# A change to a kernel

A Trainium2 kernel in raw Bass. Each change is traced through the code before it is run; then its result is given, and at the end why.

## The inputs

From the reference program:

~~~python
D_MODEL = 1024
BATCH = 1
SEQ = 1024
DEPTH = 1
HEAD_DIM = 64
NSA_HEADS = 8
NSA_KV_HEADS = 2
NSA_GROUP = NSA_HEADS // NSA_KV_HEADS
CMP_LEN = 32
CMP_STRIDE = 16
CMP_HIDDEN = 256
SEL_BLOCK = 64
SEL_TOPN = 16
NSA_WINDOW = 512
SEL_QBLK = 64
FORCE_SCORE = 1e4
DIL_PAIRS = ((128, 1), (512, 4), (2048, 16))
N_DIL_GROUPS = 3
DIL_HEADS_PER_GROUP = 4
DIL_HEADS = N_DIL_GROUPS * DIL_HEADS_PER_GROUP
QBLK = 128
NUM_BUCKETS = 32
REL_MAX_DIST = 2048
N_BIAS_HEADS = NSA_HEADS + DIL_HEADS
N_EXPERT_GROUPS = 4
EXPERTS_PER_GROUP = 8
N_EXPERTS = N_EXPERT_GROUPS * EXPERTS_PER_GROUP
TOPK_IN_GROUP = 2
D_EXPERT = 512
MOE_ROW_BLOCK = 256
RMS_EPS = 1e-6
NSA_Q_W = NSA_HEADS * HEAD_DIM
NSA_KV_W = 3 * 2 * NSA_KV_HEADS * HEAD_DIM
NSA_GATE_W = 3 * NSA_HEADS
DIL_QKV_W = 3 * DIL_HEADS * HEAD_DIM
MERGE_W = 2 * D_MODEL
IN_W = NSA_Q_W + NSA_KV_W + NSA_GATE_W + DIL_QKV_W + MERGE_W
NSA_OUT_W = NSA_HEADS * HEAD_DIM
DIL_OUT_W = DIL_HEADS_PER_GROUP * HEAD_DIM
def setup_inputs(seed: int = 0) -> dict:
    key = jax.random.key(seed)
    ks = jax.random.split(key, 24)
    def nrm(k, shape, s):
        return jax.random.normal(k, shape, jnp.float32) * s
    return {
        "x": nrm(ks[0], (BATCH, SEQ, D_MODEL), 1.0),
        "c": nrm(ks[1], (BATCH, D_MODEL), 1.0),
        "rel_bias": nrm(ks[2], (NUM_BUCKETS, N_BIAS_HEADS), 0.2),
        "ada_w": nrm(ks[3], (DEPTH, D_MODEL, 6 * D_MODEL), D_MODEL ** -0.5),
        "ada_b": nrm(ks[4], (DEPTH, 6 * D_MODEL), 0.01),
        "norm1": 1.0 + nrm(ks[5], (DEPTH, D_MODEL), 0.02),
        "norm2": 1.0 + nrm(ks[6], (DEPTH, D_MODEL), 0.02),
        "w_in": nrm(ks[7], (DEPTH, D_MODEL, IN_W), D_MODEL ** -0.5),
        "cmp_pos": nrm(ks[8], (DEPTH, 2, CMP_LEN, HEAD_DIM), 0.1),
        "cmp_w1": nrm(ks[9], (DEPTH, 2, CMP_LEN * HEAD_DIM, CMP_HIDDEN), (CMP_LEN * HEAD_DIM) ** -0.5),
        "cmp_w2": nrm(ks[10], (DEPTH, 2, CMP_HIDDEN, HEAD_DIM), CMP_HIDDEN ** -0.5),
        "w_up_nsa": nrm(ks[11], (DEPTH, NSA_OUT_W, D_MODEL), NSA_OUT_W ** -0.5),
        "w_up_dil": nrm(ks[12], (DEPTH, DIL_OUT_W, D_MODEL), DIL_OUT_W ** -0.5),
        "w_o": nrm(ks[13], (DEPTH, D_MODEL, D_MODEL), D_MODEL ** -0.5),
        "router_wg": nrm(ks[14], (DEPTH, D_MODEL, N_EXPERT_GROUPS), D_MODEL ** -0.5),
        "router_bg": nrm(ks[15], (DEPTH, N_EXPERT_GROUPS), 0.01),
        "router_we": nrm(ks[16], (DEPTH, D_MODEL, N_EXPERTS), D_MODEL ** -0.5),
        "router_be": nrm(ks[17], (DEPTH, N_EXPERTS), 0.01),
        "exp_w1": nrm(ks[18], (DEPTH, N_EXPERTS, D_MODEL, D_EXPERT), D_MODEL ** -0.5),
        "exp_w3": nrm(ks[19], (DEPTH, N_EXPERTS, D_MODEL, D_EXPERT), D_MODEL ** -0.5),
        "exp_w2": nrm(ks[20], (DEPTH, N_EXPERTS, D_EXPERT, D_MODEL), D_EXPERT ** -0.5),
        "norm_f": 1.0 + nrm(ks[21], (D_MODEL,), 0.02),
    }
def setup_inputs(seed=0):
    import zlib
    import numpy as np
    out = dict(_drawn_inputs(seed))
    spreads = {}
    factors = {'norm1': 2.962,
     'router_bg': 60.8,
     'router_be': 13.49,
     'norm_f': 7.519,
     'norm2': 2.945,
     'cmp_pos': 3.398}
    for name, (base, spread) in spreads.items():
        noise = np.random.default_rng([zlib.crc32(name.encode()), seed]).standard_normal(out[name].shape)
        drawn = base * np.exp(spread * noise) if base else spread * noise
        out[name] = __import__('jax').numpy.asarray(drawn.astype(out[name].dtype))
    for name, factor in factors.items():
        out[name] = (out[name] * factor).astype(out[name].dtype)
    return out
~~~

## The kernel

This version passes the check below. Parts that the changes do not touch are left out, as marked.

~~~python
from contextlib import ExitStack
import numpy as np
import concourse.bass as bass
from concourse import mybir
ALU = mybir.AluOpType
ACT = mybir.ActivationFunctionType
F32 = mybir.dt.float32
I32 = mybir.dt.int32
U32 = mybir.dt.uint32
AX = mybir.AxisListType.X
P = 128
BANK = 512
D = 1024
KD = D // P
S = 1024
NT = S // P
DH = 64
NSA_H, NSA_KV = 8, 2
DIL_G, DIL_H = 3, 4
HEADS = NSA_H + DIL_G * DIL_H
BUCKETS = 32
NSA_WIN = 512
WIN_TILES = NSA_WIN // P + 1
CMP_LEN, CMP_STRIDE, CMP_HID = 32, 16, 256
NC = (S - CMP_LEN) // CMP_STRIDE + 1
LP = CMP_LEN // 2
# ... lines 27 to 35 left out
FLOOR = 1.0e20
# ... lines 37 to 45 left out
R_Q, R_CK, R_CV, R_SK, R_WK, R_DQ = 0, 512, 640, 768, 896, 1024
# ... lines 47 to 93 left out
    def __init__(self, sem):
        self.sem, self.n = sem, 0
# ... lines 96 to 101 left out
class Core:
    def __init__(self, nc, ctx, args):
        self.nc, self.ctx, self.stage, self.stage_sems = nc, ctx, ctx, []
        (self.x, self.c, self.rel_bias, self.ada_w, self.ada_b, self.norm1, self.norm2, self.w_in, self.cmp_pos,
         self.cmp_w1, self.cmp_w2, self.w_up_nsa, self.w_up_dil, self.w_o, self.router_wg, self.router_bg,
         self.router_we, self.router_be, self.exp_w1, self.exp_w3, self.exp_w2, self.norm_f, self.c_small,
         self.c_onehot, self.out) = (args[name] for name in INPUTS + ("c_small", "c_onehot", "out"))
        self.psum = ctx.enter_context(nc.psum_tensor("psum", [P, 8, BANK], F32))
        self.const = self.sbuf(ctx, "const", [P, K_W])
        self.ident = self.const[:, K_ID:K_ID + P]
        self.vecT = self.sbuf(ctx, "vecT", [P, 104])
        self.cond = self.sbuf(ctx, "cond", [P, KD])
        self.mod = self.sbuf(ctx, "mod", [P, MODS])
        self.modA = self.sbuf(ctx, "modA", [P, 2, KD])
        dram = lambda name, shape, dt=F32: nc.dram_tensor(name, shape, dt).ap()
        self.d_bias = dram("d_bias", (HEADS, BIASW))
        self.d_sel = dram("d_sel", (NSA_H, P, S))
        self.d_win = dram("d_win", (NSA_H, P, WIN_TILES * P))
        self.d_cmp = dram("d_cmp", (NSA_H, P, 120))
        self.d_dtab = dram("d_dtab", (DIL_G, DIL_H, P, 2 * P))
        self.d_qk = dram("d_qk", (R_ALL, S))
        self.d_dil = dram("d_dil", (DIL_G, S, DIL_H, DH + 2))
        self.d_xn = dram("d_xn", (S, D))
        self.d_y = dram("d_y", (MAXBLK * P, D))
    def sbuf(self, ctx, name, shape, dt=F32):
        return ctx.enter_context(self.nc.sbuf_tensor("sb_" + name, shape, dt))
    def sem(self, name):
        sem = self.stage.enter_context(self.nc.semaphore(name))
# ... lines 130 to 146 left out
def settle(eng, passed):
    eng.sem_inc(passed, 1)
# ... lines 149 to 151 left out
def mod_products(eng, k, ada, slot, acc, count, before, passed=None):
# ... lines 153 to 162 left out
        mm = pe.matmul(k.psum[:, bank, j:j + 1], acc[:, j * P:(j + 1) * P], k.const[:, K_ONE:K_ONE + 1],
                       start=True, stop=True)
    mm.then_inc(done, 1)
def stage_condition_and_norm(k, hT):
    nc = k.nc
    with ExitStack() as mem:
        k.stage = mem
        sb = lambda n, s, d=F32: k.sbuf(mem, "a_" + n, s, d)
# ... lines 171 to 210 left out
        def _(act):
# ... lines 212 to 235 left out
            for kk in range(5, KD):
                act.activation(hT[:, kk, :], hT[:, kk, :], ACT.Identity, scale=k.modA[:, 0, kk:kk + 1],
                               bias=k.mod[:, kk:kk + 1]).then_inc(s_out, 1)
        @block.vector
        def _(dve):
            dve.wait_ge(s_vecps, 1)
            dve.tensor_copy(k.vecT[:, :], k.psum[:, 0, 0:104]).then_inc(s_vecT, 1)
            for i in range(4):
                two = slice(2 * i, 2 * i + 2)
# ... lines 245 to 271 left out
        def _(pe):
# ... lines 273 to 275 left out
            for c in range(2 * NT):
                t, half = divmod(c, 2)
# ... lines 278 to 301 left out
def dilated_tokens(group, slot):
    if group == 0:
        return lambda h: h[:, slot * P:(slot + 1) * P]
    if group == 1:
        r, b = divmod(slot, 2)
        return lambda h: h[:, 512 * b + r:512 * b + r + 509:4]
    return lambda h: h[:, slot:slot + 8 * (P - 1) + 1:8]
# ... lines 309 to 321 left out
def stage_projections(k, hT, vS, vD, gates, w1c, w2c, s_cw):
    nc = k.nc
    with ExitStack() as mem:
        k.stage = mem
        sb = lambda n, s, d=F32: k.sbuf(mem, "b_" + n, s, d)
        wq = [sb(f"wq{i}", [P, KD, P]) for i in range(2)]
        stage = [sb(f"stage{i}", [P, 2, BANK]) for i in range(2)]
# ... lines 329 to 361 left out
        def _(act):
# ... lines 363 to 365 left out
            for run, (col, gap, row, n, scale) in enumerate(RUNS):
# ... lines 367 to 376 left out
                with act.Fori(0, n) as i:
                    g = i + pairs_before[run]
                    for s in range(2):
# ... lines 380 to 385 left out
                        act.dma_start(k.d_qk[bass.ds(i * (2 * P) + (row + P * s), P), :],
                                      stage[s][:, :, :].rearrange("p a b -> p (a b)")).then_inc(s_store[s], 16)
            for n, (s, t) in enumerate(vjobs):
                if n % 2 == 0:
# ... lines 390 to 393 left out
                    act.copy(dst, k.psum[:, 4 + n % 4, 0:256].rearrange("p (h d) -> p h d", d=DH)).then_inc(s_va, 1)
# ... lines 395 to 417 left out
        def _(pe):
            pe.sem_inc(s_h1, 2)
            for run, (col, gap, row, n, scale) in enumerate(RUNS):
                with pe.Fori(0, n) as i:
                    g = i + pairs_before[run]
                    for s in range(2):
                        pe.wait_ge(s_w[s], 16 * g + 16)
                        for half in range(2):
                            pe.wait_ge(s_evd if half else s_eva, 2 * g + (s + 1))
# ... lines 427 to 430 left out
                            mm.then_inc(s_h1 if half else s_h0, 1)
# ... lines 432 to 442 left out
def stage_compress(k, w1c, w2c, s_cw, kc, vc):
    nc = k.nc
    with ExitStack() as mem:
        k.stage = mem
        sb = lambda n, s, d=F32: k.sbuf(mem, "c_" + n, s, d)
# ... lines 448 to 455 left out
        def _(sp):
            for kv in range(2):
                src = k.d_qk[R_CK + P * kv:R_CK + P * (kv + 1), :].rearrange("(h d) t -> d h t", d=DH)
                sp.dma_start(kT2[0:DH, kv], src).then_inc(s_k[kv], 16)
                sp.dma_start(kT2[DH:P, kv, :, 0:S - 1], src[:, :, 1:S]).then_inc(s_k[kv], 16)
        def blocks(eng, kv, done):
            eng.wait_ge(s_k[kv], 32)
            for lp in range(LP):
                src = kT2[:, kv, :, 2 * lp:2 * lp + CMP_STRIDE * (NC - 1) + 1:CMP_STRIDE]
                dst = blk[:, kv, lp, :].rearrange("p (h c) -> p h c", h=NSA_KV)
                col = 72 + LP * kv + lp
                eng.tensor_scalar(dst, src, k.vecT[:, col:col + 1], None, ALU.add).then_inc(done, 1)
        @block.gpsimd
        def _(pool):
            pool.memset(kc[:, :, :], 0.0).then_inc(s_zero, 1)
            pool.memset(vc[:, :, :], 0.0).then_inc(s_zero, 1)
            pool.wait_ge(s_zero, 2)
            pool.memset(vc[0:NC, :, DH:DH + 1], 1.0).then_inc(s_zero, 1)
            blocks(pool, 1, s_blk1)
        @block.vector
        def _(dve):
# ... lines 477 to 479 left out
            for x in range(2):
                dve.tensor_copy(kc[DH * x:DH * (x + 1), x, :], k.psum[0:DH, 4, 0:NSA_KV * NC]).then_inc(s_out, 1)
# ... lines 482 to 485 left out
        def _(act):
            for kv in range(2):
                for hc in range(2):
                    act.wait_ge(s_h, 2 * kv + hc + 1)
                    act.activation(act1[:, kv, hc, :], k.psum[:, 2 * kv + hc, 0:NSA_KV * NC], ACT.Gelu_apprx_tanh
                                   ).then_inc(s_gelu, 1)
        @block.tensor
        def _(pe):
            pe.wait_ge(s_cw, 64)
            for kv in range(2):
                pe.wait_ge(s_blk1 if kv else s_blk0, LP)
                for hc in range(2):
                    for lp in range(LP):
                        mm = pe.matmul(k.psum[:, 2 * kv + hc, 0:NSA_KV * NC], w1c[:, kv, lp, hc * P:(hc + 1) * P],
# ... lines 500 to 502 left out
            for hc in range(2):
                mm = pe.matmul(k.psum[0:DH, 4, 0:NSA_KV * NC], w2c[:, 0, hc, :], act1[:, 0, hc, :],
# ... lines 505 to 507 left out
            for h in range(NSA_KV):
                for hc in range(2):
                    mm = pe.matmul(k.psum[0:NC, 5, h * DH:(h + 1) * DH], act1[:, 1, hc, h * NC:(h + 1) * NC],
                                   w2c[:, 1, hc, :], start=(hc == 0), stop=(hc == 1))
# ... lines 512 to 537 stand in the diff
    with ExitStack() as mem:
        k.stage = mem
        sb = lambda n, s, d=F32: k.sbuf(mem, "d_" + n, s, d)
        PAIRS = NSA_H // 2
        keys = sb("keys", [P, 2, NSA_KV, S])
        b_sel, b_win, b_cmp = ([[sb(f"b_{n}{i}{x}", [P, w]) for x in range(2)] for i in range(2)]
                               for n, w in (("sel", S), ("win", WIN_TILES * P), ("cmp", 120)))
        probs = [[sb(f"probs{i}{x}", [P, S]) for x in range(2)] for i in range(3)]
        pcmp = [[sb(f"pcmp{i}{x}", [P, P]) for x in range(2)] for i in range(2)]
        turned = [sb(f"turned{i}", [P, BANK]) for i in range(TURNED)]
        nmax = sb("nmax", [P, 16])
# ... lines 549 to 551 left out
        zero = sb("zero", [P, BANK])
        s_keys, s_passed, s_clear, s_fill = (k.sem("d_" + n) for n in ("keys", "passed", "cleared", "fill"))
        s_q = [k.sem(f"d_q{i}") for i in range(PAIRS)]
        s_b = [k.sem(f"d_bias{i}") for i in range(2)]
        (s_scores, s_biased, s_probs, s_turned, s_cact, s_cdve, s_summed, s_small, s_scaled, s_added, s_fin) = (
            k.sem("d_" + n) for n in ("scores", "biased", "probs", "turned", "copied_act", "copied_dve", "summed",
# ... lines 558 to 588 stand in the diff
            for br, row in ((0, R_SK), (1, R_WK)):
                for x in range(2):
                    sp.dma_start(keys[DH * x:DH * (x + 1), br, :, :],
                                 k.d_qk[row:row + P, :].rearrange("(h d) t -> d h t", d=DH)).then_inc(s_keys, 16)
# ... lines 593 to 599 stand in the diff
                    sp.dma_start(b_win[i % 2][x][:, :], k.d_win[h]).then_inc(s_b[i % 2], 16)
                    sp.dma_start(b_cmp[i % 2][x][:, 0:119], k.d_cmp[h][:, 0:119]).then_inc(s_b[i % 2], 16)
                if i + 1 < PAIRS:
                    sp.dma_start(q[:, i + 1, :], k.d_qk[R_Q + P * (i + 1):R_Q + P * (i + 2), :]).then_inc(s_q[i + 1], 16)
        @block.tensor
        def _(pe):
# ... lines 606 to 693 stand in the diff
                    dve.reciprocal(inv, den).then_inc(s_small, 1)
                    dve.wait_ge(s_small, 3 * u + 2)
                    gate = gates[:, t, :].rearrange("p (g h) -> p h g", g=3)[:, 2 * i:2 * i + 2, :]
                    dve.tensor_tensor(coef.rearrange("p (x g) -> p x g", x=2), inv.rearrange("p (x g) -> p x g", x=2),
                                      gate, ALU.mult).then_inc(s_small, 1)
                    dve.wait_ge(s_small, 3 * u + 3)
                    if u >= 2:
# ... lines 701 to 715 stand in the diff
                for x in range(2):
                    pool.memset(pcmp[i][x][:, :], 0.0).then_inc(s_clear, 1)
            pool.memset(zero[:, :], 0.0).then_inc(s_clear, 1)
            pool.wait_ge(s_clear, 5)
            first = 2 * S // P
# ... lines 721 to 727 stand in the diff
                pool.wait_ge(s_added, 2 * u + 1)
                pool.tensor_tensor(o_nsa[:, t, 2 * DH * i:2 * DH * (i + 1)].rearrange("p (x d) -> p x d", x=2),
                                   psums[u % 2][:, :, :], parts[u % 2][:, :, 2, :], ALU.add).then_inc(s_added, 1)
            pool.wait_ge(s_fill, 16)
def stage_dilated(k, vD, spare):
    nc = k.nc
    with ExitStack() as mem:
        k.stage = mem
        sb = lambda n, s, d=F32: k.sbuf(mem, "e_" + n, s, d)
        SETS = DIL_G * DIL_H // 2
        q = [spare[:, n, :] for n in range(SETS)]
# ... lines 739 to 745 stand in the diff
            k.sem("e_" + n) for n in ("passed", "scores", "biased", "probs", "turned", "copied_act", "copied_dve",
# ... lines 747 to 773 stand in the diff
            for n, (i, g) in enumerate(sets):
                r = DIL_H * DH * g + P * i
                sp.dma_start(q[n][:, :], k.d_qk[R_DQ + r:R_DQ + r + P, :]).then_inc(s_in[n], 16)
                sp.dma_start(keys[n][:, :], k.d_qk[R_DK + r:R_DK + r + P, :]).then_inc(s_in[n], 16)
                w = 2 * P if g < 2 else P
                sp.dma_start(bias[n][:, :, 0:w], k.d_dtab[g, 2 * i:2 * i + 2].rearrange("h p w -> p h w")[:, :, 0:w]
                             ).then_inc(s_in[n], 16)
            for n, (i, g) in enumerate(sets):
                sp.wait_ge(s_staged, NT // 2 * (n + 1))
                st = stage[n][:, :, :, :].rearrange("p t x c -> p t (x c)")
                rows = k.d_dil[g, :, 2 * i:2 * i + 2, :]
                for half in range(2):
                    four = slice(4 * half, 4 * half + 4)
# ... lines 787 to 789 left out
                    elif g == 1:
                        sp.dma_start(rows.rearrange("(b j r) h c -> b j r (h c)", b=2, r=4)[half], st[:, half::2, :]
# ... lines 792 to 795 left out
            sp.wait_ge(s_store, 16 * 2 * SETS)
        @block.tensor
        def _(pe):
            for s in range(NS + 2):
                if s < NS:
                    n, slot = steps[s]
# ... lines 802 to 889 stand in the diff
        k.stage = mem
        sb = lambda n, s, d=F32: k.sbuf(mem, "f_" + n, s, d)
# ... lines 892 to 895 left out
        part = [sb(f"part{g}", [P, NT, DIL_H, DH]) for g in range(DIL_G)]
        s_dl, s_v, s_w, s_part1, s_sum, s_tr, s_eva, s_evd = (k.sem("f_" + n) for n in (
            "dl", "dve", "weights", "part1", "sum", "transposed", "evac_act", "evac_dve"))
        o_dil = part[0]
# ... lines 900 to 907 left out
        def _(dve):
# ... lines 909 to 937 left out
            dve.tensor_tensor(o_dil[:, :, :, :], part[0][:, :, :, :], part[1][:, :, :, :], ALU.add).then_inc(s_sum, 1)
            for n, (c, tg) in enumerate(groups):
                if n % 2 and c >= 4:
                    dve.wait_ge(s_tr, n + 1)
                    dve.tensor_copy(oT[:, c, tg * BANK:(tg + 1) * BANK], k.psum[:, n % 4, :]).then_inc(s_evd, 1)
        @block.gpsimd
        def _(pool):
            pool.wait_ge(s_v, 15)
            wide = w[:, 1].unsqueeze(3).to_broadcast([P, NT, DIL_H, DH])
            pool.tensor_tensor(part[1][:, :, :, :], dl[:, 1, :, :, 0:DH], wide, ALU.mult).then_inc(s_part1, 1)
        @block.scalar
        def _(act):
            act.wait_ge(s_v, 5)
            act.activation(w[:, :, :, :], w[:, :, :, :], ACT.Exp).then_inc(s_w, 1)
            for n, (c, tg) in enumerate(groups):
                if n % 2 == 0 or c < 4:
                    act.wait_ge(s_tr, n + 1)
                    act.copy(oT[:, c, tg * BANK:(tg + 1) * BANK], k.psum[:, n % 4, :]).then_inc(s_eva, 1)
        @block.tensor
        def _(pe):
            for n, (c, tg) in enumerate(groups):
# ... lines 959 to 962 left out
                for q in range(4):
                    t = 4 * tg + q
                    src = o_nsa[:, t, c * P:(c + 1) * P] if c < 4 else \
# ... lines 966 to 968 left out
def stage_merge(k, hT, oT, mT, acc, g1row, g2row, w_o, s_wo):
    nc = k.nc
    with ExitStack() as mem:
        k.stage = mem
        sb = lambda n, s, d=F32: k.sbuf(mem, "g_" + n, s, d)
# ... lines 974 to 981 left out
        s_passed, s_gb, s_accp = k.sem("g_pool_passed"), k.sem("g_ada_b"), k.sem("g_dve_passed")
# ... lines 983 to 1008 left out
        def _(act):
            act.sem_inc(s_sig, 4)
            with act.Fori(0, KD // 2) as i:
                for u in range(4):
                    act.wait_ge(s_gate, 4 * i + (u + 5))
                    act.wait_ge(s_mul, 4 * i + (u + 3))
                    src = k.psum[:, 2 * (u % 2):2 * (u % 2) + 2, :]
# ... lines 1016 to 1043 left out
        def _(pool):
            pool.sem_inc(s_sum, 4)
            with pool.Fori(0, KD // 2) as i:
                for u in range(4):
                    pool.wait_ge(s_mul, 4 * i + (u + 5))
                    settle(pool, s_passed)
                    s, half = divmod(u, 2)
# ... lines 1051 to 1054 left out
        def _(pe):
            pe.sem_inc(s_gate, 4)
            pe.sem_inc(s_up, 4)
            with pe.Fori(0, KD // 2) as i:
                for u in range(4):
                    s, half = divmod(u, 2)
# ... lines 1061 to 1082 left out
def stage_out(k, mT, g1row, w_o, x2, logits, s_wo):
    nc = k.nc
    with ExitStack() as mem:
        k.stage = mem
        sb = lambda n, s, d=F32: k.sbuf(mem, "h_" + n, s, d)
# ... lines 1088 to 1152 left out
        def _(dve):
            for t in range(NT + 1):
                if t < NT:
# ... lines 1156 to 1161 left out
                    col = slice(t, t + 1)
# ... lines 1163 to 1191 left out
        def _(act):
            for t in range(NT + 1):
                if t < NT:
                    col = slice(t, t + 1)
# ... lines 1196 to 1201 left out
                if t >= 1:
# ... lines 1203 to 1206 left out
                    for kk in range(4, KD):
                        act.activation(h2T[u % 2][:, kk, :], k.psum[:, 5, (kk - 4) * P:(kk - 3) * P], ACT.Identity,
                                       scale=k.modA[:, 1, kk:kk + 1], bias=k.mod[:, 24 + kk:25 + kk]).then_inc(s_ha, 1)
# ... lines 1210 to 1212 left out
        k.stage = mem
        sb = lambda n, s, d=F32: k.sbuf(mem, "m_" + n, s, d)
# ... lines 1215 to 1241 left out
        both = sb("both", [P, NT, NE])
# ... lines 1243 to 1246 left out
        dest, blkno, row = (sb(n, [P, 2, NT]) for n in ("dest", "blkno", "row"))
# ... lines 1248 to 1257 left out
        (s_gp, s_up, s_xt, s_ht, s_y, s_silu, s_hh, s_hc, s_xe, s_yo, s_copied) = (k.sem("m_" + n) for n in (
            "gate_ps", "up_ps", "x_turned", "h_turned", "y_ps", "silu", "hidden", "hT", "xT", "y", "idx_copied"))
        s_ya = [k.sem(f"m_rows{t}") for t in range(NT)]
        s_fs = k.sem("m_final")
        s_add, s_ss, s_var, s_std, s_rstd, s_fin = (k.sem("m_" + n) for n in (
            "added", "ss", "var", "std", "rstd", "fin"))
        s_passed = k.sem("m_pool_passed")
# ... lines 1265 to 1551 left out
def kernel(**inputs):
# ... lines 1553 to 1560 left out
    for name, value in given.items():
        a = _np.ascontiguousarray(value)
        arrays[f"in_{name}_dram"] = a
        args[name] = nc.dram_tensor(f"in_{name}_dram", a.shape, _mybir.dt.from_np(a.dtype), kind="ExternalInput").ap()
    args["out"] = nc.dram_tensor("out_0_dram", (1, S, D), _mybir.dt.float32, kind="ExternalOutput").ap()
# ... lines 1566 to 1568 left out
~~~

## The check

Each version is built for the chip and then run in the instruction-level simulator with its race detector on. The run must end, and the outputs must be finite and agree with the reference within bounds. A version can fail by a data race, a semaphore race, a deadlock, NaN or inf, wrong values, a read of memory that it has not written, or a refusal by the build. The simulator fills memory that was never written with NaN and refuses most reads of bytes that still belong to an earlier tile. The race detector takes semaphore waits and drains, with what follows from them, as order. Queue order serves between TensorE's matmuls and transposes, except in the row-tile case below; on another engine it does not order a compute instruction's write after an earlier compute instruction's read, whatever the distance. It also counts as data races, when nothing orders them, two engines on one PSUM bank and 32-partition quadrant, reads included; two matmuls from different row tiles of one tiling mode into one bank and quadrant; and two Pool instructions in which different Q7 cores both read or both write the same 16 partitions, the cores being counted from each operand's start partition. A wait on an engine's compute instruction covers its earlier compute instructions. Most reads of SBUF or PSUM bytes last written under another tensor's name are refused, padding included.

## Change 1, to the kernel above

~~~diff
--- before.py
+++ after.py
@@ -512,26 +512,26 @@
             mm.then_inc(s_o, 1)
 TURNED = 8
 class Turns:
-    def __init__(self, widths):
-        self.chunks, self.where, self.engine, self.count = [], [], [], []
+    def __init__(self, steps, banks):
+        self.banks = banks
+        self.chunks, self.engine, self.count = [], [], []
         done = {0: 0, 1: 0}
-        for n in widths:
-            tiles = [(x, j) for x in range(2) for j in range(n)]
-            mine, at = [], {}
+        for jobs in steps:
+            tiles = [(x, n, j) for x in range(2) for n, width in enumerate(jobs) for j in range(width)]
+            mine = []
             for first in range(0, len(tiles), 4):
-                c = len(self.engine)
-                part = tiles[first:first + 4]
-                mine.append((c, part))
-                at.update({tile: (c, q) for q, tile in enumerate(part)})
-                self.engine.append(c % 2)
-                done[c % 2] += 1
-                self.count.append(done[c % 2])
+                mine.append((len(self.engine), tiles[first:first + 4]))
+                e = 1 if first == 4 else 0
+                self.engine.append(e)
+                done[e] += 1
+                self.count.append(done[e])
             self.chunks.append(mine)
-            self.where.append(at)
     def last(self, s):
         return self.chunks[s][-1][0] + 1
-    def pair_of(self, c):
+    def step_of(self, c):
         return next(s for s, mine in enumerate(self.chunks) if mine[-1][0] >= c)
+    def of(self, s, engine):
+        return [(c, part) for c, part in self.chunks[s] if self.engine[c] == engine]
 def stage_nsa(k, vS, gates, kc, vc, o_nsa, q):
     assert S // 64 <= 16
     nc = k.nc
@@ -558,31 +558,26 @@
                                       "small", "scaled", "added", "finished"))
         s_copied = (s_cact, s_cdve)
         CMP, SEL, WIN = 0, 1, 2
-        steps = [(i, t, kind) for i in range(PAIRS) for t in reversed(range(NT)) for kind in (SEL, CMP, WIN)]
+        steps = [(i, t, kinds) for i in range(PAIRS) for t in reversed(range(NT)) for kinds in ((SEL,), (WIN, CMP))]
         low = lambda t, kind: max(0, t - WIN_TILES + 1) if kind == WIN else 0
-        ntiles = [1 if kind == CMP else t + 1 - low(t, kind) for i, t, kind in steps]
-        width = [NC if kind == CMP else P * n for (i, t, kind), n in zip(steps, ntiles)]
-        turns = Turns(ntiles)
+        ntiles = lambda t, kind: 1 if kind == CMP else t + 1 - low(t, kind)
+        width = lambda t, kind: NC if kind == CMP else P * ntiles(t, kind)
+        offset = lambda t, kind: width(t, WIN) if kind == CMP else 0
+        turns = Turns([[ntiles(t, kind) for kind in kinds] for i, t, kinds in steps], (4, 5, 6))
         NS = len(steps)
-        big = [s for s in range(NS) if steps[s][2] != CMP]
-        cmp_ = [s for s in range(NS) if steps[s][2] == CMP]
-        def tile(s, x):
-            return pcmp[cmp_.index(s) % 2][x] if steps[s][2] == CMP else probs[big.index(s) % 3][x]
-        def tile_before(s):
-            mine, n = (cmp_, 2) if steps[s][2] == CMP else (big, 3)
-            at = mine.index(s)
-            return mine[at - n] if at >= n else None
-        def bias(s, x):
-            i, t, kind = steps[s]
-            if kind == CMP:
+        OUT = 7
+        before = [sum(2 * len(kinds) for _, _, kinds in steps[:s]) for s in range(NS + 1)]
+        score_no = lambda s, n, x: before[s] + 2 * n + x + 1
+        soft_no = lambda s, n, x: before[s] + len(steps[s][2]) * x + n + 1
+        def tile(s, n, x):
+            return pcmp[s // 2 % 2][x] if steps[s][2][n] == CMP else probs[s % 3][x]
+        def bias(s, n, x):
+            i, t, kinds = steps[s]
+            if kinds[n] == CMP:
                 return b_cmp[i % 2][x][:, 8 * (NT - 1 - t):8 * (NT - 1 - t) + NC]
-            if kind == SEL:
-                return b_sel[i % 2][x][:, S - width[s]:S]
-            return b_win[i % 2][x][:, WIN_TILES * P - width[s]:WIN_TILES * P]
-        def out(s, x):
-            i, t, kind = steps[s]
-            col = (3 * x + kind) * (DH + 1)
-            return 6 + (s // 3) % 2, slice(col, col + DH + 1)
+            if kinds[n] == SEL:
+                return b_sel[i % 2][x][:, S - width(t, SEL):S]
+            return b_win[i % 2][x][:, WIN_TILES * P - width(t, WIN):WIN_TILES * P]
         block = k.block(mem)
         @block.sync
         def _(sp):
@@ -593,7 +588,7 @@
             sp.dma_start(q[:, 0, :], k.d_qk[R_Q:R_Q + P, :]).then_inc(s_q[0], 16)
             for i in range(PAIRS):
                 if i >= 2:
-                    sp.wait_ge(s_biased, 2 * 3 * NT * (i - 1))
+                    sp.wait_ge(s_biased, before[2 * NT * (i - 1)])
                 for x in range(2):
                     h = 2 * i + x
                     sp.dma_start(b_sel[i % 2][x][:, :], k.d_sel[h]).then_inc(s_b[i % 2], 16)
@@ -606,88 +601,86 @@
             pe.wait_ge(s_keys, 64)
             for s in range(NS + 2):
                 if s < NS:
-                    i, t, kind = steps[s]
-                    if s % (3 * NT) == 0:
+                    i, t, kinds = steps[s]
+                    if s % (2 * NT) == 0:
                         pe.wait_ge(s_q[i], 16)
-                    lo = low(t, kind)
-                    for col in range(0, width[s], BANK):
-                        for x in range(2):
-                            if col == 0 and s >= 1:
-                                pe.wait_ge(s_biased, 2 * s - 1 + x)
-                            half = slice(DH * x, DH * (x + 1))
-                            w = min(BANK, width[s] - col)
-                            rhs = (kc[half, x, (i // 2) * NC:(i // 2 + 1) * NC] if kind == CMP else
-                                   keys[half, kind - 1, i // 2, lo * P + col:lo * P + col + w])
-                            mm = pe.matmul(k.psum[:, 2 * x + col // BANK, 0:w], q[half, i, t * P:(t + 1) * P], rhs,
-                                           start=True, stop=True)
-                            if col + BANK >= width[s]:
-                                mm.then_inc(s_scores, 1)
+                    for x in range(2):
+                        if s >= 1:
+                            pe.wait_ge(s_biased, soft_no(s - 1, len(steps[s - 1][2]) - 1, x))
+                    for n, kind in enumerate(kinds):
+                        lo, off = low(t, kind), offset(t, kind)
+                        for col in range(0, width(t, kind), BANK):
+                            for x in range(2):
+                                half = slice(DH * x, DH * (x + 1))
+                                w = min(BANK, width(t, kind) - col)
+                                rhs = (kc[half, x, (i // 2) * NC:(i // 2 + 1) * NC] if kind == CMP else
+                                       keys[half, kind - 1, i // 2, lo * P + col:lo * P + col + w])
+                                at = (off + col) % BANK
+                                mm = pe.matmul(k.psum[:, 2 * x + (off + col) // BANK, at:at + w],
+                                               q[half, i, t * P:(t + 1) * P], rhs, start=True, stop=True)
+                                if col + BANK >= width(t, kind):
+                                    mm.then_inc(s_scores, 1)
+                v = s - 1
+                if 0 <= v < NS:
+                    kinds = steps[v][2]
+                    for c, part in turns.chunks[v]:
+                        x, n, _ = part[-1]
+                        pe.wait_ge(s_probs, soft_no(v, n, x))
+                        if c >= 3:
+                            pe.wait_ge(s_copied[turns.engine[c - 3]], turns.count[c - 3])
+                        for pos, (x, n, j) in enumerate(part):
+                            mm = pe.transpose(k.psum[:, 4 + c % 3, pos * P:(pos + 1) * P],
+                                              tile(v, n, x)[:, j * P:(j + 1) * P], k.ident)
+                        mm.then_inc(s_turned, 1)
                 v = s - 2
                 if 0 <= v < NS:
-                    i, t, kind = steps[v]
-                    if v % 3 == 0 and v // 3 >= 2:
-                        pe.wait_ge(s_fin, v // 3 - 1)
+                    i, t, kinds = steps[v]
+                    if v % 2 == 0 and v >= 2:
+                        pe.wait_ge(s_fin, v // 2)
                     for c, part in turns.chunks[v]:
                         pe.wait_ge(s_copied[turns.engine[c]], turns.count[c])
-                        for pos, (x, j) in enumerate(part):
-                            bank, cols = out(v, x)
+                        for pos, (x, n, j) in enumerate(part):
+                            kind = kinds[n]
+                            col = (3 * x + kind) * (DH + 1)
                             rhs = vc[:, i // 2, :] if kind == CMP else vS[:, low(t, kind) + j, 2 * (kind - 1) + i // 2, :]
                             for h in range(2):
-                                mm = pe.matmul(k.psum[DH * h:DH * (h + 1), bank, cols],
+                                mm = pe.matmul(k.psum[DH * h:DH * (h + 1), OUT, col:col + DH + 1],
                                                turned[c % TURNED][:, pos * P + DH * h:pos * P + DH * (h + 1)], rhs,
-                                               start=(j == 0), stop=(j == ntiles[v] - 1))
+                                               start=(j == 0), stop=(j == ntiles(t, kind) - 1))
                     mm.then_inc(s_summed, 1)
-                v = s - 1
-                if 0 <= v < NS:
-                    for c, part in turns.chunks[v]:
-                        pe.wait_ge(s_probs, 2 * v + part[-1][0] + 1)
-                        if c >= 2:
-                            pe.wait_ge(s_copied[turns.engine[c - 2]], turns.count[c - 2])
-                        for pos, (x, j) in enumerate(part):
-                            mm = pe.transpose(k.psum[:, 4 + c % 2, pos * P:(pos + 1) * P],
-                                              tile(v, x)[:, j * P:(j + 1) * P], k.ident)
-                        mm.then_inc(s_turned, 1)
         @block.scalar
         def _(act):
+            def copy(c, part):
+                n = len(part) * P
+                act.wait_ge(s_turned, c + 1)
+                if c >= TURNED:
+                    act.wait_ge(s_summed, turns.step_of(c - TURNED) + 1)
+                act.copy(turned[c % TURNED][:, 0:n], k.psum[:, 4 + c % 3, 0:n]).then_inc(s_cact, 1)
             for s in range(NS + 1):
+                mine = turns.of(s - 1, 0) if s >= 1 else []
                 if s < NS:
+                    i, t, kinds = steps[s]
                     for x in range(2):
-                        col = (2 * s + x) % 16
-                        act.wait_ge(s_biased, 2 * s + x + 1)
-                        act.activation(tile(s, x)[:, 0:width[s]], tile(s, x)[:, 0:width[s]], ACT.Exp, scale=-1.0,
-                                       bias=nmax[:, col:col + 1]).then_inc(s_probs, 1)
-                v = s - 1
-                if 0 <= v:
-                    for c, part in turns.chunks[v]:
-                        if turns.engine[c] == 0:
-                            n = len(part) * P
-                            act.wait_ge(s_turned, c + 1)
-                            if c >= TURNED:
-                                act.wait_ge(s_summed, turns.pair_of(c - TURNED) + 1)
-                            act.copy(turned[c % TURNED][:, 0:n], k.psum[:, 4 + c % 2, 0:n]).then_inc(s_cact, 1)
+                        for n, kind in enumerate(kinds):
+                            if mine:
+                                copy(*mine.pop(0))
+                            no = soft_no(s, n, x)
+                            p = tile(s, n, x)[:, 0:width(t, kind)]
+                            act.wait_ge(s_biased, no)
+                            act.activation(p, p, ACT.Exp, scale=-1.0, bias=nmax[:, no % 16:no % 16 + 1]
+                                           ).then_inc(s_probs, 1)
+                for c, part in mine:
+                    copy(c, part)
         @block.vector
         def _(dve):
             dve.wait_ge(s_clear, 4)
             for s in range(NS + 3):
-                if s < NS:
-                    i, t, kind = steps[s]
-                    if s % (3 * NT) == 0:
-                        dve.wait_ge(s_b[i % 2], 96 * (i // 2 + 1))
-                    for x in range(2):
-                        col = (2 * s + x) % 16
-                        dve.wait_ge(s_scores, 2 * s + x + 1)
-                        if tile_before(s) is not None:
-                            dve.wait_ge(s_turned, turns.last(tile_before(s)))
-                        settle(dve, s_passed)
-                        src = k.psum[:, 2 * x:2 * x + 2, :].rearrange("p a b -> p (a b)")[:, 0:width[s]]
-                        dve.tensor_tensor_reduce(tile(s, x)[:, 0:width[s]], src, bias(s, x), -1.0, FLOOR, ALU.add,
-                                                 ALU.min, nmax[:, col:col + 1]).then_inc(s_biased, 1)
                 v = s - 3
-                if 0 <= v and v % 3 == 2:
-                    u = v // 3
+                if 0 <= v and v % 2 == 1:
+                    u = v // 2
                     i, t, _ = steps[v]
                     den, inv, coef = (small[:, u % 2, n, :] for n in range(3))
-                    sums = k.psum[:, 6 + u % 2, 0:6 * (DH + 1)].rearrange("p (a d) -> p a d", d=DH + 1)
+                    sums = k.psum[:, OUT, 0:6 * (DH + 1)].rearrange("p (a d) -> p a d", d=DH + 1)
                     dve.wait_ge(s_summed, v + 1)
                     dve.tensor_scalar(den, sums[:, :, DH], 0.5, None, ALU.max).then_inc(s_small, 1)
                     dve.wait_ge(s_small, 3 * u + 1)
@@ -701,15 +694,26 @@
                         dve.wait_ge(s_added, 2 * (u - 1))
                     dve.tensor_tensor(parts[u % 2][:, :, :, :].rearrange("p x g d -> p (x g) d"), sums[:, :, 0:DH],
                                       coef.unsqueeze(2).to_broadcast([P, 6, DH]), ALU.mult).then_inc(s_fin, 1)
-                v = s - 1
-                if 0 <= v < NS:
-                    for c, part in turns.chunks[v]:
-                        if turns.engine[c] == 1:
-                            n = len(part) * P
-                            dve.wait_ge(s_turned, c + 1)
-                            if c >= TURNED:
-                                dve.wait_ge(s_summed, turns.pair_of(c - TURNED) + 1)
-                            dve.tensor_copy(turned[c % TURNED][:, 0:n], k.psum[:, 4 + c % 2, 0:n]).then_inc(s_cdve, 1)
+                if s < NS:
+                    i, t, kinds = steps[s]
+                    if s % (2 * NT) == 0:
+                        dve.wait_ge(s_b[i % 2], 96 * (i // 2 + 1))
+                    for x in range(2):
+                        for n, kind in enumerate(kinds):
+                            no, w, off = soft_no(s, n, x), width(t, kind), offset(t, kind)
+                            dve.wait_ge(s_scores, score_no(s, n, x))
+                            if s >= 3:
+                                dve.wait_ge(s_turned, turns.last(s - 3))
+                            settle(dve, s_passed)
+                            src = k.psum[:, 2 * x:2 * x + 2, :].rearrange("p a b -> p (a b)")[:, off:off + w]
+                            dve.tensor_tensor_reduce(tile(s, n, x)[:, 0:w], src, bias(s, n, x), -1.0, FLOOR, ALU.add,
+                                                     ALU.min, nmax[:, no % 16:no % 16 + 1]).then_inc(s_biased, 1)
+                for c, part in (turns.of(s - 1, 1) if 1 <= s <= NS else []):
+                    n = len(part) * P
+                    dve.wait_ge(s_turned, c + 1)
+                    if c >= TURNED:
+                        dve.wait_ge(s_summed, turns.step_of(c - TURNED) + 1)
+                    dve.tensor_copy(turned[c % TURNED][:, 0:n], k.psum[:, 4 + c % 3, 0:n]).then_inc(s_cdve, 1)
         @block.gpsimd
         def _(pool):
             for i in range(2):
@@ -721,7 +725,7 @@
             pool.dma_start(k.d_y[first * P:, :].rearrange("(p b) (h d) -> p (b h) d", p=P, d=BANK),
                            zero[:, :].unsqueeze(1).to_broadcast([P, (MAXBLK - first) * D // BANK, BANK])).then_inc(s_fill, 16)
             for u in range(PAIRS * NT):
-                i, t, _ = steps[3 * u]
+                i, t, _ = steps[2 * u]
                 pool.wait_ge(s_fin, u + 1)
                 pool.tensor_tensor(psums[u % 2][:, :, :], parts[u % 2][:, :, 0, :], parts[u % 2][:, :, 1, :], ALU.add
                                    ).then_inc(s_added, 1)
@@ -739,7 +743,7 @@
         keys = [sb(f"keys{n}", [P, S]) for n in range(SETS)]
         bias = [sb(f"bias{n}", [P, 2, 2 * P]) for n in range(SETS)]
         stage = [sb(f"stage{n}", [P, NT, 2, DH + 2]) for n in range(SETS)]
-        probs = [[sb(f"probs{i}{x}", [P, 2 * P]) for x in range(2)] for i in range(4)]
+        probs = [[sb(f"probs{i}{x}", [P, BANK]) for x in range(2)] for i in range(3)]
         turned = [sb(f"turned{i}", [P, BANK]) for i in range(TURNED)]
         s_in = [k.sem(f"e_in{n}") for n in range(SETS)]
         (s_passed, s_scores, s_biased, s_probs, s_turned, s_cact, s_cdve, s_summed, s_staged, s_store) = (
@@ -747,27 +751,29 @@
                                       "summed", "staged", "store"))
         s_copied = (s_cact, s_cdve)
         sets = [(i, g) for i in range(DIL_H // 2) for g in range(DIL_G)]
-        steps = [(n, slot) for n in range(SETS) for slot in range(NT)]
-        group = lambda s: sets[steps[s][0]][1]
-        two = lambda s: group(s) == 0 and steps[s][1] > 0 or group(s) == 1 and steps[s][1] % 2 == 1
+        steps = [(n, slot) for n in range(SETS) for slot in range(0, NT, 2)]
         NS = len(steps)
-        ntiles = [2 if two(s) else 1 for s in range(NS)]
-        turns = Turns(ntiles)
-        def score_keys(s, half):
+        def ntiles(s, m):
             n, slot = steps[s]
-            g = group(s)
+            g = sets[n][1]
+            return 2 if g == 0 and slot + m > 0 or g == 1 and m == 1 else 1
+        turns = Turns([[ntiles(s, 0), ntiles(s, 1)] for s in range(NS)], (4, 5))
+        soft_no = lambda s, m, x: 4 * s + 2 * x + m + 1
+        def score_keys(s, m, half):
+            n, slot = steps[s]
+            g, slot = sets[n][1], slot + m
             mine = keys[n][half, :]
             if g == 0:
-                return mine[:, (slot + 1 - ntiles[s]) * P:(slot + 1) * P]
+                return mine[:, (slot + 1 - ntiles(s, m)) * P:(slot + 1) * P]
             if g == 1:
                 r = slot // 2
-                return mine[:, r:r + (S if two(s) else S // 2) - 3:4]
+                return mine[:, r:r + (S if ntiles(s, m) == 2 else S // 2) - 3:4]
             return dilated_tokens(g, slot)(mine)
-        def score_bias(s, x):
+        def score_bias(s, m, x):
             b = bias[steps[s][0]]
-            if group(s) == 2:
+            if sets[steps[s][0]][1] == 2:
                 return b[:, x, 0:P]
-            return b[:, x, 2 * P - ntiles[s] * P:2 * P]
+            return b[:, x, 2 * P - ntiles(s, m) * P:2 * P]
         block = k.block(mem)
         @block.sync
         def _(sp):
@@ -802,88 +808,94 @@
                     if slot == 0:
                         pe.wait_ge(s_in[n], 48)
                     if s >= 2:
-                        pe.wait_ge(s_biased, 2 * (s - 1))
-                    for x in range(2):
-                        half = slice(DH * x, DH * (x + 1))
-                        pe.matmul(k.psum[:, 2 * (s % 2) + x, 0:ntiles[s] * P], dilated_tokens(group(s), slot)(q[n][half, :]),
-                                  score_keys(s, half), start=True, stop=True).then_inc(s_scores, 1)
+                        pe.wait_ge(s_biased, 4 * (s - 1))
+                    for m in range(2):
+                        for x in range(2):
+                            half = slice(DH * x, DH * (x + 1))
+                            pe.matmul(k.psum[:, 2 * (s % 2) + x, 2 * P * m:2 * P * m + ntiles(s, m) * P],
+                                      dilated_tokens(sets[n][1], slot + m)(q[n][half, :]),
+                                      score_keys(s, m, half), start=True, stop=True).then_inc(s_scores, 1)
+                v = s - 1
+                if 0 <= v < NS:
+                    for c, part in turns.chunks[v]:
+                        x, m, _ = part[-1]
+                        pe.wait_ge(s_probs, soft_no(v, m, x))
+                        if c >= 2:
+                            pe.wait_ge(s_copied[turns.engine[c - 2]], turns.count[c - 2])
+                        for pos, (x, m, j) in enumerate(part):
+                            col = (2 * m + j) * P
+                            mm = pe.transpose(k.psum[:, 4 + c % 2, pos * P:(pos + 1) * P],
+                                              probs[v % 3][x][:, col:col + P], k.ident)
+                        mm.then_inc(s_turned, 1)
                 v = s - 2
                 if 0 <= v < NS:
                     n, slot = steps[v]
                     i, g = sets[n]
-                    if v % 2 == 0 and v >= 4:
-                        pe.wait_ge(s_staged, v // 2 - 1)
+                    if v >= 2:
+                        pe.wait_ge(s_staged, v - 1)
                     for c, part in turns.chunks[v]:
                         pe.wait_ge(s_copied[turns.engine[c]], turns.count[c])
-                        for pos, (x, j) in enumerate(part):
-                            col = (2 * (v % 2) + x) * (DH + 1)
+                        for pos, (x, m, j) in enumerate(part):
+                            col = (2 * m + x) * (DH + 1)
                             for h in range(2):
-                                mm = pe.matmul(k.psum[DH * h:DH * (h + 1), 6 + (v // 2) % 2, col:col + DH + 1],
+                                mm = pe.matmul(k.psum[DH * h:DH * (h + 1), 6 + v % 2, col:col + DH + 1],
                                                turned[c % TURNED][:, pos * P + DH * h:pos * P + DH * (h + 1)],
-                                               vD[:, g, slot + 1 - ntiles[v] + j, 2 * i + x, :],
-                                               start=(j == 0), stop=(j == ntiles[v] - 1))
+                                               vD[:, g, slot + m + 1 - ntiles(v, m) + j, 2 * i + x, :],
+                                               start=(j == 0), stop=(j == ntiles(v, m) - 1))
                     mm.then_inc(s_summed, 1)
-                v = s - 1
-                if 0 <= v < NS:
-                    for c, part in turns.chunks[v]:
-                        pe.wait_ge(s_probs, 2 * v + part[-1][0] + 1)
-                        if c >= 2:
-                            pe.wait_ge(s_copied[turns.engine[c - 2]], turns.count[c - 2])
-                        for pos, (x, j) in enumerate(part):
-                            mm = pe.transpose(k.psum[:, 4 + c % 2, pos * P:(pos + 1) * P],
-                                              probs[v % 4][x][:, j * P:(j + 1) * P], k.ident)
-                        mm.then_inc(s_turned, 1)
         @block.scalar
         def _(act):
+            def copy(c, part):
+                w = len(part) * P
+                act.wait_ge(s_turned, c + 1)
+                if c >= TURNED:
+                    act.wait_ge(s_summed, turns.step_of(c - TURNED) + 1)
+                act.copy(turned[c % TURNED][:, 0:w], k.psum[:, 4 + c % 2, 0:w]).then_inc(s_cact, 1)
             for s in range(NS + 1):
+                mine = turns.of(s - 1, 0) if s >= 1 else []
                 if s < NS:
                     n, slot = steps[s]
-                    w = ntiles[s] * P
                     for x in range(2):
-                        act.wait_ge(s_biased, 2 * s + x + 1)
-                        act.activation(probs[s % 4][x][:, 0:w], probs[s % 4][x][:, 0:w], ACT.Exp, scale=-1.0,
-                                       bias=stage[n][:, slot, x, DH + 1:DH + 2]).then_inc(s_probs, 1)
-                v = s - 1
-                if 0 <= v:
-                    for c, part in turns.chunks[v]:
-                        if turns.engine[c] == 0:
-                            w = len(part) * P
-                            act.wait_ge(s_turned, c + 1)
-                            if c >= TURNED:
-                                act.wait_ge(s_summed, turns.pair_of(c - TURNED) + 1)
-                            act.copy(turned[c % TURNED][:, 0:w], k.psum[:, 4 + c % 2, 0:w]).then_inc(s_cact, 1)
+                        for m in range(2):
+                            if mine:
+                                copy(*mine.pop(0))
+                            p = probs[s % 3][x][:, 2 * P * m:2 * P * m + ntiles(s, m) * P]
+                            act.wait_ge(s_biased, soft_no(s, m, x))
+                            act.activation(p, p, ACT.Exp, scale=-1.0, bias=stage[n][:, slot + m, x, DH + 1:DH + 2]
+                                           ).then_inc(s_probs, 1)
+                for c, part in mine:
+                    copy(c, part)
         @block.vector
         def _(dve):
             for s in range(NS + 3):
+                v = s - 3
+                if 0 <= v:
+                    n, slot = steps[v]
+                    dve.wait_ge(s_summed, v + 1)
+                    dve.tensor_copy(stage[n][:, slot:slot + 2, :, 0:DH + 1],
+                                    k.psum[:, 6 + v % 2, 0:4 * (DH + 1)].rearrange("p (t x d) -> p t x d", t=2, x=2)
+                                    ).then_inc(s_staged, 1)
                 if s < NS:
                     n, slot = steps[s]
-                    w = ntiles[s] * P
                     if slot == 0:
                         dve.wait_ge(s_in[n], 48)
                     for x in range(2):
-                        dve.wait_ge(s_scores, 2 * s + x + 1)
-                        if s >= 4:
-                            dve.wait_ge(s_turned, turns.last(s - 4))
-                        settle(dve, s_passed)
-                        dve.tensor_tensor_reduce(probs[s % 4][x][:, 0:w], k.psum[:, 2 * (s % 2) + x, 0:w],
-                                                 score_bias(s, x), -1.0, FLOOR, ALU.add, ALU.min,
-                                                 stage[n][:, slot, x, DH + 1:DH + 2]).then_inc(s_biased, 1)
-                v = s - 3
-                if 0 <= v and v % 2 == 1:
-                    n, slot = steps[v]
-                    dve.wait_ge(s_summed, v + 1)
-                    dve.tensor_copy(stage[n][:, slot - 1:slot + 1, :, 0:DH + 1],
-                                    k.psum[:, 6 + (v // 2) % 2, 0:4 * (DH + 1)].rearrange("p (t x d) -> p t x d", t=2, x=2)
-                                    ).then_inc(s_staged, 1)
-                v = s - 1
-                if 0 <= v < NS:
-                    for c, part in turns.chunks[v]:
-                        if turns.engine[c] == 1:
-                            w = len(part) * P
-                            dve.wait_ge(s_turned, c + 1)
-                            if c >= TURNED:
-                                dve.wait_ge(s_summed, turns.pair_of(c - TURNED) + 1)
-                            dve.tensor_copy(turned[c % TURNED][:, 0:w], k.psum[:, 4 + c % 2, 0:w]).then_inc(s_cdve, 1)
+                        for m in range(2):
+                            w = ntiles(s, m) * P
+                            dve.wait_ge(s_scores, 4 * s + 2 * m + x + 1)
+                            if s >= 3:
+                                dve.wait_ge(s_turned, turns.last(s - 3))
+                            settle(dve, s_passed)
+                            dve.tensor_tensor_reduce(probs[s % 3][x][:, 2 * P * m:2 * P * m + w],
+                                                     k.psum[:, 2 * (s % 2) + x, 2 * P * m:2 * P * m + w],
+                                                     score_bias(s, m, x), -1.0, FLOOR, ALU.add, ALU.min,
+                                                     stage[n][:, slot + m, x, DH + 1:DH + 2]).then_inc(s_biased, 1)
+                for c, part in (turns.of(s - 1, 1) if 1 <= s <= NS else []):
+                    w = len(part) * P
+                    dve.wait_ge(s_turned, c + 1)
+                    if c >= TURNED:
+                        dve.wait_ge(s_summed, turns.step_of(c - TURNED) + 1)
+                    dve.tensor_copy(turned[c % TURNED][:, 0:w], k.psum[:, 4 + c % 2, 0:w]).then_inc(s_cdve, 1)
 def stage_join(k, o_nsa, oT):
     nc = k.nc
     with ExitStack() as mem:
~~~

### Trace

1. The diff, hunk by hunk.
 - `Turns`: takes a list of jobs per step. Tiles run x-major, then n, then j. The second chunk of a step goes to Vector, the others to Scalar. `where` goes, `step_of` and `of` come in.
 - `stage_nsa` tables: steps become (SEL), then (WIN, CMP), so NS = 2·8·4 = 64. CMP scores stand at column `width(t, WIN)` behind the WIN scores. Turning banks are 4, 5, 6 and sums are in bank 7. `before`, `score_no` and `soft_no` are new.
 - Sync: the bias reload waits on `before[...]`.
 - Tensor, NSA: scores, then transposes of s-1, then sums of s-2.
 - Scalar, NSA: copies interleaved with Exp.
 - Vector, NSA: finish v = s-3 first, then scores, then copies.
 - Pool: `steps[2 * u]`.
 - `stage_dilated`: two slots per step, probs 3×2×[P, 512], scores of slot m at columns 256m of bank 2(s%2)+x, sums in bank 6 + v%2.

2. `Turns`, NSA s=0 (t=7, SEL): 16 tiles give chunks 0..3 with engines 0,1,0,0 and counts 1,1,2,3. Step 1 (WIN 5, CMP 1) has 12 tiles: chunks 4,5,6 with engines 0,1,0. The last step pair has t=0: SEL has 2 tiles in one chunk, and (WIN, CMP) has 4 tiles in one chunk. `first == 4` never holds there, so Vector gets none. Both engines copy their chunks in ascending order, which matches `count`.

3. Do the semaphore numbers agree? `before` = 0, 2, 6, 8, 12... For s=1 Tensor raises `s_scores` in the order WIN x0 (3), WIN x1 (4), CMP x0 (5), CMP x1 (6). `score_no` is 2+2n+x+1, giving 3, 4, 5, 6. Vector raises `s_biased` in x-major order: x0 WIN 3, x0 CMP 4, x1 WIN 5, x1 CMP 6. `soft_no` is 2+2x+n+1, which gives the same. Scalar follows that order too, so `s_probs` agrees.

4. Does a cycle form in the first trips? Tensor at s=1 waits `s_biased` 1 and 2, from Vector's s=0, then scores step 1 and transposes chunks 0..3. Chunk 3 waits for the copy of chunk 0, which Scalar makes before any Exp of step 1. Vector at s=1 needs only scores 3..6, already issued, then copies chunk 1. Tensor at s=2 waits `soft_no(1,1,0)` = 4 and `soft_no(1,1,1)` = 6, both in Vector's s=1. Chunk 4 waits for chunk 1's copy, made at the end of that trip. At s=4 Tensor's sums of v=2 wait `s_fin` 1, which Vector raises at the start of its s=4 once `s_summed` is 2, from Tensor's s=3. Nothing closes a circle.

5. Can `TURNED` stall? Copying the chunk with index 0 in a SEL step waits for the sums of chunk c-8. The preceding steps hold 3 and 4 chunks, so c-8 lies four steps before Tensor's current trip or earlier, and those sums are issued. Smaller t reaches further back. Index 3 of a step reaches the step two before its own or an earlier one, also summed in an earlier trip. At the end, s=65, only sums of v=63 remain, and Vector finishes v=63 at s=66. No hang appears.

6. PSUM bank 7: the sums at v=2 follow `s_fin` 1, which is raised by the last Vector read of that bank for u=0. Since a wait on a compute instruction covers the engine's earlier compute instructions, the read for `den` is covered too. Closed.

7. PSUM banks 4..6: chunk c waits for the copy of c-3 into the same bank. Closed by `pe.wait_ge(s_copied[turns.engine[c - 3]], turns.count[c - 3])`.

8. Score banks 0..3 at s=1, t=7. WIN is 640 wide and CMP has `off` = 640, NC = (1024-32)//16+1 = 63. For x=0: WIN writes bank 0 columns 0..511, then bank 1 columns 0..127. CMP goes to bank 0 + 640//512 = 1, `at` = 128, columns 128..190. Nothing overlaps byte for byte, and `start=True` clears only bits, so WIN data stay.

9. Can Vector read bank 1 while Tensor writes CMP x0 there? Tensor's only score waits, `pe.wait_ge(s_biased, soft_no(s - 1, ...))`, stand before the whole `for n, kind` loop and concern step 0. Between WIN x0's `mm.then_inc(s_scores, 1)` (value 3) and the CMP x0 matmul there is no wait. Vector's WIN x0 job does `dve.wait_ge(s_scores, score_no(s, n, x))` with 3 and then reads `src = ...[:, off:off + w]` = columns 0..639, banks 0 and 1 on all 128 partitions. CMP x0 raises the semaphore to 5, which Vector waits for only before its next job. So the read of bank 1 and the matmul write of bank 1 have no order either way.

10. The same for other t: t=0..2 puts CMP in bank 0 beside WIN, t=4..7 in bank 1 beside WIN's tail. Only t=3 (width 512) keeps them apart for x=0. For x=1, Vector's WIN job first passes its x0 CMP wait, value 5, yet CMP x1 raises to 6, so bank 3 is exposed as well. The Trainium skill's PSUM page says a TensorE write and a VectorE read on one bank and quadrant collide even at disjoint columns, and that the guard must be by bank × quadrant. In the old text CMP was a step of its own, guarded by `s_biased`.

11. Dilated scores: m=0 x0 goes to bank 2(s%2), columns from 0, raising 4s+1; m=1 x0 goes to the same bank, columns from 256, raising 4s+3, with no wait between. Vector reads m=0 x0 after `4 * s + 2 * m + x + 1` = 4s+1. This is the same unordered bank pair.

12. Tile reuse: `probs[s % 3]` and `pcmp[s // 2 % 2]` are rewritten after `s_turned` reaches `turns.last(s - 3)`, which covers s-4 too. `nmax` reuses a column after 16 numbers, over five steps, behind that same wait. Dilated sums: v=2 waits `s_staged` 1, the read of v=0 from bank 6. Dilated probs grow from 8 KiB to 12 KiB per partition; the stage's total cannot be formed from the printed lines.

13. Weighing: numbering, tile reuse and progress hold. The fault met first is at NSA s=1, i=0, t=7: Vector's WIN read of bank 1 against Tensor's CMP x0 write in bank 1, same quadrants, with no wait between. It does not depend on data, and the dilated stage repeats it. The forecast is a data race by PSUM bank conflict.

Verdict before the run: it fails with a data race (chance of passing: 6 in 100).

### Result

The version failed with a data race.

~~~text
PsumBankConflict: PSUM bank conflict (core 0): DVE READ(psum) and the earlier PE WRITE(psum) both use PSUM bank 1, partitions 0-31, and nothing orders them: the earlier instruction is PE instruction #746 and engine DVE is only synchronized with PE instructions through #744.
Prior Instruction I-1745 :  PE Matmult out=[dt.float32@psum_set+640:[[4096, 128], [1, 63]]] in=[dt.float32@sb_kc_set:[[252, 64], [1, 63]], dt.float32@sb_oT_set+896:[[6144, 64], [1, 128]]] start_tensor_calc=True stop_tensor_calc=True tile_size=(64, 128) tile_position=(0, 0)  update:S[d_scores]++1
Current Instruction I-5120 : DVE TENSOR_TENSOR_REDUCE_ADD_MIN out=[dt.float32@sb_d_probs10_set:[[1024, 128], [1, 640]], dt.float32@sb_d_nmax_set+3:[[16, 128], [1, 1]]] in=[dt.float32@psum_set:[[4096, 128], [1, 640]], dt.float32@sb_d_b_win00_set:[[640, 128], [1, 640]], 100000000000000000000, -1] isa_opcode=174 verify=True op_name=TENSOR_TENSOR_REDUCE_ADD_MIN rd1_en=True subdim=0 shape=CustomDveShape.TTSS imm2=0.0 row=1 perf_max=0 stateful=False 
~~~

## Trying a fix

Step 9 found this fault. PE instruction #746 is the CMP x0 matmul, 63 columns at offset 640 in bank 1; Vector's 640-column WIN read is synchronized only through #744, the last WIN x0 matmul. Step 11 names the dilated repeat, mended here too.

~~~diff
--- before.py
+++ after.py
@@ -702,5 +702,5 @@
                         for n, kind in enumerate(kinds):
                             no, w, off = soft_no(s, n, x), width(t, kind), offset(t, kind)
-                            dve.wait_ge(s_scores, score_no(s, n, x))
+                            dve.wait_ge(s_scores, score_no(s, len(kinds) - 1, x))
                             if s >= 3:
                                 dve.wait_ge(s_turned, turns.last(s - 3))
@@ -883,5 +883,5 @@
                         for m in range(2):
                             w = ntiles(s, m) * P
-                            dve.wait_ge(s_scores, 4 * s + 2 * m + x + 1)
+                            dve.wait_ge(s_scores, 4 * s + x + 3)
                             if s >= 3:
                                 dve.wait_ge(s_turned, turns.last(s - 3))
~~~

Vector now waits for the last score job of its x, 5 or 6 at NSA step 1 and 4s+3 or 4s+4 in the dilated stage, so every matmul into the banks it reads is done. Tensor issues those jobs without needing anything Vector does in the same step, so no circle forms. No space is added. The remaining risk is a later fault, in turning or sums, that the first stop hid. Chance of passing: 88 in 100.

The patched version passed the check.

The run confirms that the patched version passes the check; it was not run on a chip. The new waits order the conflicting accesses, so this is a cure. It gives up the overlap of Vector's WIN read with the CMP matmul of the same x, even at t=3, where they use different banks, and the like overlap of m=0 with m=1. No run tested the dilated line alone, so its need rests on the code.

## Why change 1 failed

The deciding rule, which the check applies and the Trainium skill's PSUM page states, is that a TensorE write and a VectorE read on one bank and quadrant conflict even at disjoint columns, unless something orders them. Before the change CMP was a step of its own, and its matmuls waited behind `s_biased` for Vector's read of the step before.

A run on a chip could go wrong too: that page reports `PSUM_COLLISION` and wrong read data when the accesses overlap. This pair was not run on a chip.

The trace in hindsight. The forecast of a data race was right. Steps 8 and 9 decided it, and they hold: CMP x0 goes to a bank that the WIN read, released at 3, also covers. Step 11's second fault was never reached by the failing run. The patched version does not have it, since its wait is 4s+x+3. As that version keeps the rest of the change, its pass settles for the check the questions of steps 4 and 5 on progress, step 12 on tile reuse, and the dilated space total that step 12 could not form.

To carry over. When two matmul jobs that signal separately are packed into one PSUM bank, check another engine's read of the first job against every write into a bank and quadrant that the read touches, and not just against the writes to its own columns. Each such write must be ordered before the read or after it.
